# A change to a kernel

A Trainium2 kernel in Tile. Each change is traced through the code before it is run; then its result is given, and at the end why.

## The inputs

From the reference program:

~~~python
D_MODEL = 1024
BATCH = 1
SEQ = 512
DEPTH = 2
D_MIX = D_MODEL
POOL_WIDTH = 256
POOL_WINDOWS = (2, 4, 8, 16)
POOL_GROUP = POOL_WIDTH // len(POOL_WINDOWS)
NSA_HEADS = 8
HEAD_DIM = 64
NSA_WIDTH = NSA_HEADS * HEAD_DIM
NSA_KV_HEADS = 2
NSA_REP = NSA_HEADS // NSA_KV_HEADS
KV_WIDTH = NSA_KV_HEADS * HEAD_DIM
CMP_BLOCK = 32
CMP_STRIDE = 16
CMP_HIDDEN = 128
SLC_BLOCK = 64
SLC_TOP_N = 16
WINDOW = 512
Q_BLOCK = 128
ROPE_THETA = 10000.0
FORCE_BONUS = 1e4
NEG_INF = -1e30
SSM_WIDTH = 256
SSM_GROUP = 16
SSM_GROUPS = SSM_WIDTH // SSM_GROUP
SSM_STATE = 64
DT_MIN = 1e-3
DT_MAX = 1e-1
D_FF = 2816
LN_EPS = 1e-5
ALPHA = (2.0 * DEPTH) ** 0.25
BETA = (8.0 * DEPTH) ** -0.25
IN_COLS = POOL_WIDTH + NSA_WIDTH + 6 * KV_WIDTH + 3 * NSA_HEADS + SSM_WIDTH
SPLITS = (POOL_WIDTH,
          POOL_WIDTH + NSA_WIDTH,
          POOL_WIDTH + NSA_WIDTH + 6 * KV_WIDTH,
          POOL_WIDTH + NSA_WIDTH + 6 * KV_WIDTH + 3 * NSA_HEADS)
~~~

The reference program's inputs, by name, type and shape:

~~~text
x: float32 [1, 512, 1024]
ln_g: float32 [2, 3, 1024]
ln_b: float32 [2, 3, 1024]
ffn1_in: float32 [2, 1024, 5632]
ffn1_out: float32 [2, 2816, 1024]
ffn2_in: float32 [2, 1024, 5632]
ffn2_out: float32 [2, 2816, 1024]
w_in: float32 [2, 1024, 1816]
w_out: float32 [2, 1024, 1024]
pool_w: float32 [2, 4, 64, 64]
pool_scale: float32 [2, 256]
cmp_pe_k: float32 [2, 32, 64]
cmp_pe_v: float32 [2, 32, 64]
cmp_k_w1: float32 [2, 2048, 128]
cmp_k_w2: float32 [2, 128, 64]
cmp_v_w1: float32 [2, 2048, 128]
cmp_v_w2: float32 [2, 128, 64]
ssm_lam_re: float32 [2, 16, 64]
ssm_lam_im: float32 [2, 16, 64]
ssm_log_dt: float32 [2, 16]
ssm_b_re: float32 [2, 16, 64, 16]
ssm_b_im: float32 [2, 16, 64, 16]
ssm_c_re: float32 [2, 16, 16, 64]
ssm_c_im: float32 [2, 16, 16, 64]
ssm_d: float32 [2, 16, 16]
ssm_glu_w: float32 [2, 256, 256]
ssm_glu_b: float32 [2, 256]
~~~

## The kernel

This version passes the check below. Parts that the changes do not touch are left out, as marked.

~~~python
from contextlib import ExitStack
import concourse.bass as bass
import concourse.tile as tile
from concourse import mybir
from concourse._compat import with_exitstack
F32 = mybir.dt.float32
F32R = mybir.dt.float32r
AF = mybir.ActivationFunctionType
ALU = mybir.AluOpType
AX = mybir.AxisListType
PSUM = bass.MemoryType.PSUM
L = 2
SEQ = 512
NT = SEQ // 128
D = 1024
KD = D // 128
FF = 2816
KF = FF // 128
ALPHA = (2.0 * L) ** 0.25
EPS = 1e-5
NEG = -1e30
GELU_C = 0.7978845608028654
GELU_A = 0.044715
EULER = 2.718281828459045
INV_2PI = 0.15915494309189535
MAGIC = 12582912.0
PI2_A = 6.28125
PI2_B = 0.0019340515136718750
PI2_C = 1.2556659146363256e-06
W_SLOT = 1040
CH = 4
NCH = SEQ // CH
CONST_COLS = dict(ident=128, cos=256, sin=256, invw=2, corr=32, row31=1)
MASK_COLS = 256
BLOB_COLS = dict(wp=256, ps=2, gw=512, gb=2,
                 w2k=128, w2v=64, pek=16, pev=16)
PAR_COLS = dict(lr=16, li=16, ldt=16)
def offsets(cols):
    out, at = {}, 0
    for name, n in cols.items():
        out[name] = (at, n)
        at += n
    return out, at
CONST_OFF, CONST_N = offsets(CONST_COLS)
BLOB_OFF, BLOB_N = offsets(BLOB_COLS)
PAR_OFF, PAR_N = offsets(PAR_COLS)
class Weights:
    QUAD = ("x1g", "x1u", "x2g", "x2u", "x4", "x3g", "x3u")
    def __init__(self, nc, stage, split, items, slots):
        self.nc, self.stage, self.split, self.items, self.slots = nc, stage, split, items, slots
        self.loads, self.first = [], []
        for kind, aps in items:
            self.first.append(len(self.loads))
            self.loads += [(ap, n, kind == "raw", i % 2 if kind == "x1g" else 0)
                           for i, (ap, n) in enumerate(aps)]
        self.first.append(len(self.loads))
        self.loaded = {}
        self.n_loaded = 0
        self.ready = {}
        self.n_ready = 0
        self.live = set()
        self.alt = {}
        self.hold = len(items)
        self.raws = self.sums = None
        self.quad = {}
    def load(self, upto):
        while self.n_loaded < min(upto, len(self.loads)):
            i = self.n_loaded
            ap, n, raw, second = self.loads[i]
            if second and self.raws is None:
                break
            self.n_loaded += 1
            if raw:
                continue
            if second:
                t = self.raws.tile([128, 1024], F32, tag="sb", name=f"sb{i}")
            else:
                t = self.stage.tile([128, 1024], F32, tag="st", name=f"st{i}")
            self.nc.sync.dma_start(t[:, :n], ap)
            self.loaded[i] = t
    def parts(self, hi, lo, t):
        self.nc.scalar.activation(hi, t, AF.Copy)
        self.nc.vector.tensor_tensor(lo, t, hi.bitcast(F32), op=ALU.subtract)
    def prep(self):
        nc, i = self.nc, self.n_ready
        kind, aps = self.items[i]
        l0 = self.first[i]
        self.n_ready += 1
        if kind == "raw":
            self.load(l0 + 6)
            t = self.split.tile([128, W_SLOT], F32, tag="wh", name=f"wh{i}")[:, :1024]
            nc.sync.dma_start(t[:, :aps[0][1]], aps[0][0])
            self.live.add(i)
            self.ready[i] = t
            return
        if i in self.alt:
            pool, th, tl = self.alt[i], "u", "u"
            hi, lo = (pool.tile([128, 1024], F32R, tag=g, name=f"{n}{i}") for g, n in ((th, "wh"), (tl, "wl")))
        else:
            self.live.add(i)
            at = slice(0, 1024) if kind == "unit" else slice(W_SLOT - 1024, W_SLOT)
            hi, lo = (self.split.tile([128, W_SLOT], F32R, tag=g, name=f"{g}{i}")[:, at] for g in ("wh", "wl"))
        self.ready[i] = (hi, lo)
        if kind == "unit":
            self.load(l0 + 1)
            t, n = self.loaded.pop(l0), aps[0][1]
            self.parts(hi[:, :n], lo[:, :n], t[:, :n])
            self.load(l0 + 4)
            return
        if kind == "x1g":
            self.load(l0 + 4)
            self.quad = {c: self.loaded.pop(l0 + k) for k, c in enumerate(("ga", "gb", "ua", "ub"))}
        self.quad_item(kind, hi, lo)
        self.load(l0 + 4)
    def quad_item(self, kind, hi, lo):
        ve, po, q = self.nc.vector, self.nc.gpsimd, self.quad
        f, r = slice(0, 512), slice(512, 1024)
        if kind == "x4":
            for h, n in ((f, "gb"), (r, "ub")):
                self.parts(hi[:, h], lo[:, h], q[n][:, r])
            return
        g = kind[2]
        a, b = q[g + "a"], q[g + "b"]
        if kind[:2] == "x1":
            s = self.sums.tile([128, 1024], F32, tag="u", name="sum" + g)
            q[g + "s"] = s
            po.tensor_tensor(s[:, f], b[:, f], b[:, r], op=ALU.add)
            src = a
        elif kind[:2] == "x2":
            src = q[g + "s"]
            ve.tensor_tensor(src[:, r], src[:, f], a[:, f], op=ALU.subtract)
            po.tensor_tensor(b[:, f], a[:, f], b[:, f], op=ALU.subtract)
        else:
            src = b
            ve.tensor_tensor(b[:, r], a[:, r], q[g + "s"][:, r], op=ALU.subtract)
        self.parts(hi, lo, src)
    def pump(self, n=1, full=False):
        for _ in range(n):
            i = self.n_ready
            if i >= min(len(self.items), self.hold):
                break
            if i not in self.alt and len(self.live) >= self.slots - (not full):
                break
            if self.items[i][0] == "x1g" and self.raws is None:
                break
            self.prep()
    def get(self, i):
        while self.n_ready <= i:
            self.prep()
        return self.ready[i]
    def done(self, i, n=1, full=False):
        self.ready.pop(i, None)
        self.live.discard(i)
        self.pump(n, full)
class Trunk:
    def __init__(self, ctx, tc, io, plan):
        self.tc, self.nc, self.io, self.plan = tc, tc.nc, io, plan
        nc = self.nc
        self.const = ctx.enter_context(tc.tile_pool(name="const", bufs=1))
        self.stage = ctx.enter_context(tc.tile_pool(name="stage", bufs=3))
        self.slots = 6
        self.wpool = ctx.enter_context(tc.tile_pool(name="wsplit", bufs=self.slots))
        self.small = ctx.enter_context(tc.tile_pool(name="small", bufs=8))
        self.psum = ctx.enter_context(tc.tile_pool(name="psum", bufs=8, space=PSUM))
        self.n_ps = 0
        self.h = self.const.tile([128, NT, D], F32, name="h")
        prm = ("mag", "cos", "sin", "fr", "fi", "a1r", "a1i", "a2r", "a2i", "a3r", "a3i", "a4r", "a4i")
        self.prm = {n: self.const.tile([128, 16], F32, name="prm_" + n) for n in prm[:2]}
        self.xh = self.const.tile([128, KD, SEQ], F32R, name="xh")
        self.xl = self.const.tile([128, KD, SEQ], F32R, name="xl")
        self.cst = self.const.tile([128, CONST_N], F32, name="cst")
        self.expo = self.const.tile([128, 1], F32, name="expo")
        self.ident_r = self.const.tile([128, 128], F32R, name="ident_r")
        self.mask_r = self.const.tile([128, 128], F32R, name="mask_r")
        self.cmask = self.const.tile([128, NT, 32], F32, name="cmask")
        self.blob = self.const.tile([128, BLOB_N], F32, name="blob")
        self.par = self.const.tile([128, PAR_N], F32, name="par")
        self.bd = self.const.tile([128, 2, 256], F32, name="bd")
        self.hb = self.const.tile([128, 2], F32, name="hb")
        self.prm |= {n: self.const.tile([128, 16], F32, name="prm_" + n) for n in prm[2:]}
        self.unit_at = {}
        self.prepared = False
        self.W = Weights(nc, self.stage, self.wpool, self.weight_items(), self.slots)
    def c(self, name):
        o, n = CONST_OFF[name]
        return self.cst[:, o:o + n]
    def f(self, name):
        o, n = BLOB_OFF[name]
        return self.blob[:, o:o + n]
    def bank(self, name="b"):
        self.n_ps += 1
        return self.psum.tile([128, 512], F32, tag="ps", name=f"{name}{self.n_ps}")
    def weight_items(self):
        io, items = self.io, []
        def add(key, aps, kind="unit"):
            self.unit_at.setdefault(key, len(items))
            items.extend((kind, [(a, a.shape[-1])]) for a in aps)
        for kind, l in self.plan:
            if kind in ("f1", "f2"):
# ... lines 200 to 202 left out
                for j in range(n, KF, 2):
                    at = [io[w_in][l, u] for u in (2 * j, 2 * j + 2, 2 * j + 1, 2 * j + 3)]
                    self.unit_at["quad", kind, l, j] = len(items)
                    items.extend((k, [(a, 1024) for a in at] if k == "x1g" else []) for k in Weights.QUAD)
                self.unit_at["out", kind, l] = len(items)
                add((kind, l), [io[w_out][l, k] for k in range(KF)])
            else:
                key = (kind, l)
                add(key, [io["w_b"][l, u] for u in range(4)] + [io["w_s"][l, u] for u in range(2)]
                    + [io["w_t"][l, u] for u in range(2)])
                add(key, [io["w1k"][l, u] for u in range(2)], "raw")
                add(key, [io["w_c"][l, u, :, :n] for u, n in enumerate((840, 840, 560))])
                add(key, [io["w1v"][l, u] for u in range(2)], "raw")
                add(key, [io["w_a"][l, u] for u in range(4)]
                    + [io["w_out"][l, k] for k in (0, 1, 6, 7, 2, 3, 4, 5)])
        return items
    def start(self):
        nc, io, W = self.nc, self.io, self.W
        st = [W.stage.tile([128, 1024], F32, tag="st", name=f"st{u}") for u in range(2)]
        hi = [W.split.tile([128, W_SLOT], F32R, tag="wh", name=f"wh{u}")[:, :1024] for u in range(2)]
        lo = [W.split.tile([128, W_SLOT], F32R, tag="wl", name=f"wl{u}")[:, :1024] for u in range(2)]
        def parts(h, l, src):
            nc.scalar.activation(h, src, AF.Copy)
            nc.vector.tensor_tensor(l, src, h.bitcast(F32), op=ALU.subtract)
        with self.tc.tile_pool(name="x_in", bufs=8) as xp:
            warm = xp.tile([128, SEQ], mybir.dt.bfloat16, name="warm", bufs=1)
            nc.vector.memset(warm, 0.0)
            ps = self.bank("warm")
            for _ in range(WARM):
                nc.tensor.matmul(ps, lhsT=warm[:, :128], rhs=warm, start=True, stop=True)
            ts = [xp.tile([128, SEQ], F32, tag="xt", name=f"xt{k}") for k in range(KD)]
            def piece(u, c, run):
                if run:
                    parts(hi[u][:, c], lo[u][:, c], st[u][:, c])
                else:
                    nc.sync.dma_start(st[u][:, c], W.loads[u][0][:, c])
            def column(k, run):
                if run:
                    parts(self.xh[:, k], self.xl[:, k], ts[k])
                else:
                    nc.sync.dma_start(ts[k], io["xT"][k])
            a, b = slice(0, 256), slice(256, 1024)
            for run in (False, True):
                piece(0, a, run)
                column(0, run)
                piece(1, a, run)
                column(1, run)
                piece(0, b, run)
                column(2, run)
                piece(1, b, run)
                for k in range(3, KD):
                    column(k, run)
                if not run:
                    W.n_loaded = 2
                    W.load(3)
        for u in range(2):
            W.ready[u] = (hi[u], lo[u])
            W.live.add(u)
        W.n_ready = 2
        nc.gpsimd.memset(self.expo, -0.5)
        nc.gpsimd.memset(self.bd, 0.0)
    def mm3(self, out, ah, al, bh, bl, start, stop, skip=False):
        mm = self.nc.tensor.matmul
        mm(out, lhsT=ah, rhs=bh, start=start, stop=False, skip_group_check=skip)
        mm(out, lhsT=ah, rhs=bl, start=False, stop=False, skip_group_check=skip)
        mm(out, lhsT=al, rhs=bh, start=False, stop=stop, skip_group_check=skip)
    def m_tile(self, u, ps, c0, c1):
        self.m_tiles([u], [ps], c0, c1)
    def m_tiles(self, us, ps, c0, c1):
        ws = [self.W.get(u) for u in us]
        for k in range(KD):
            w = slice(128 * k, 128 * k + 128)
            for (wh, wl), p in zip(ws, ps):
                self.mm3(p[:, c0:c1], wh[:, w], wl[:, w], self.xh[:, k, c0:c1],
                         self.xl[:, k, c0:c1], k == 0, k == KD - 1)
    def norm_a(self, t, ps, scale, eps):
        st = self.norm_stats(t)
        for f in range(2):
            self.norm_sum(t, f, ps, scale)
        for f in range(2):
            self.norm_half(t, f, st)
        return self.norm_end(t, st, eps)
    def norm_stats(self, t):
        return self.small.tile([128, 2, 6], F32, tag="bn", name=f"bn{t}")
    def norm_sum(self, t, f, ps, scale):
        h = self.h[:, t, 512 * f:512 * f + 512]
        self.nc.vector.scalar_tensor_tensor(h, h, scale, ps[f], op0=ALU.mult, op1=ALU.add)
    def norm_half(self, t, f, st):
        self.nc.vector.bn_stats(st[:, f], self.h[:, t, 512 * f:512 * f + 512])
    def norm_end(self, t, st, eps):
        nc = self.nc
        mv = self.small.tile([128, 4], F32, tag="mv", name=f"mv{t}")
        nc.vector.bn_aggr(mv[:, 0:2], st)
        nc.vector.tensor_scalar(mv[:, 2:3], mv[:, 1:2], eps, None, op0=ALU.add)
        nc.gpsimd.tensor_tensor(mv[:, 2:3], mv[:, 2:3], self.expo, op=ALU.pow)
        return mv
    def store(self, t, c):
        self.nc.sync.dma_start(self.io["out"][0, 128 * t:128 * t + 128, c], self.h[:, t, c])
    def norm_b(self, t, mv, c=slice(0, D)):
        nc, h = self.nc, self.h[:, t, c]
        nc.vector.scalar_tensor_tensor(h, h, mv[:, 0:1], self.g[:, c], op0=ALU.subtract, op1=ALU.mult)
        nc.vector.scalar_tensor_tensor(h, h, mv[:, 2:3], self.b[:, c], op0=ALU.mult, op1=ALU.add)
        if self.last:
            self.store(t, c)
    def norm_c(self, t, mv, c):
        nc, po, h = self.nc, self.nc.gpsimd, self.h[:, t, c]
        po.tensor_tensor(mv[:, 3:4], mv[:, 0:1], mv[:, 2:3], op=ALU.mult)
        po.tensor_scalar(mv[:, 3:4], mv[:, 3:4], -1.0, None, op0=ALU.mult)
        nc.scalar.activation(h, h, AF.Identity, scale=mv[:, 2:3], bias=mv[:, 3:4])
        po.tensor_tensor(h, h, self.g[:, c], op=ALU.mult)
        po.tensor_tensor(h, h, self.b[:, c], op=ALU.add)
        self.store(t, c)
    def to_xt(self, t):
        nc = self.nc
        ident = self.c("ident")
        q = slice(128 * t, 128 * t + 128)
        for f in range(2):
            ps = self.bank("tx")
# ... lines 321 to 327 left out
    def load_gb(self, g, b, l, i):
        nc, io = self.nc, self.io
        self.g, self.b = g, b
        nc.sync.dma_start(self.g, io["ln_g"][l, i].partition_broadcast(128))
        nc.sync.dma_start(self.b, io["ln_b"][l, i].partition_broadcast(128))
    def tail_and_head(self, tail, ps, scale, eps, nxt):
        W, last = self.W, self.last
        def norm(t):
            self.norm_b(t, self.norm_a(t, ps[t], scale, eps))
# ... lines 337 to 340 left out
        if last:
            mv = self.norm_a(2, ps[2], scale, eps)
            self.norm_c(2, mv, slice(CUT, D))
            st = self.norm_stats(3)
            for f in range(2):
# ... lines 346 to 348 left out
                if f == 0:
                    self.norm_b(2, mv, slice(0, CUT))
            mv = self.norm_end(3, st, eps)
            for f in range(2):
                self.norm_b(3, mv, slice(512 * f, 512 * f + 512))
            return None
        self.to_xt(0)
# ... lines 356 to 362 left out
        if nxt[0] == "mix":
            hp = [self.bank("b") for _ in range(2)]
            for t in range(2):
                for k, _ in enumerate(self.tokens(u0, 512, 2, t, hp[t])):
                    if k == XT_AT[t]:
                        self.to_xt(2 + t)
            W.pump(2, full=True)
            return hp
        hp = [self.bank("hd") for _ in range(4)]
        for i in range(4):
            self.m_tile(u0 + i, hp[i], 0, 256)
            if i in (1, 2):
                self.to_xt(1 + i)
        W.pump(2, full=True)
        for i in range(4):
            self.m_tile(u0 + i, hp[i], 256, 512)
        return hp
    def project(self, lhs, u0, ks, tail_ks, ps, prefetch=None):
        W, mm = self.W, self.nc.tensor.matmul
        first = ks[0] if ks else tail_ks[0]
        def one(t, k, u, last, fs=(0, 1)):
            ah, al = lhs(k)
            wh, wl = W.get(u)
            q = slice(128 * t, 128 * t + 128)
            for a, w, end in ((ah, wh, False), (ah, wl, False), (al, wh, last)):
                for f in fs:
                    mm(ps[t][f], lhsT=a[:, q], rhs=w[:, 512 * f:512 * f + 512],
                       start=(k == first and a is ah and w is wh), stop=end)
        for i, k in enumerate(ks):
            if prefetch:
                prefetch(i)
            for t in range(NT):
                one(t, k, u0 + i, False)
            W.done(u0 + i, 2 if len(ks) - i <= 6 else 1)
        if prefetch:
            prefetch(len(ks))
        u1 = u0 + len(ks)
        def tail(t, i0, i1, fs=(0, 1)):
            for i in range(i0, i1):
                one(t, tail_ks[i], u1 + i, i == len(tail_ks) - 1, fs)
        return tail
    def ffn(self, kind, l, head, nxt):
        nc, W, u0 = self.nc, self.W, self.unit_at[kind, l]
# ... lines 406 to 408 left out
        with ExitStack() as c:
            ap = c.enter_context(self.tc.tile_pool(name="act", bufs=12 if with_quads else 13))
            e = ExitStack()
            if with_quads:
                tp = e.enter_context(self.tc.tile_pool(name="quads", bufs=1, side="right"))
                W.raws = e.enter_context(self.tc.tile_pool(name="raws", bufs=2, side="right"))
                W.sums = ap
                op = e.enter_context(self.tc.tile_pool(name="outs", bufs=2, side="right"))
            else:
                gb = c.enter_context(self.tc.tile_pool(name="gb", bufs=1))
            for k in range(KF - TAIL, KF):
                W.alt[uo + k] = ap
            acts = []
            first = head is None
            def finish_pair(j, g, u):
                if j % 2 == 0:
                    acts.append(ap.tile([128, 2, SEQ], F32, tag="u", name=f"a{j}"))
                a = acts[-1][:, j % 2]
                nc.scalar.activation(a, g, AF.Silu)
                nc.vector.tensor_tensor(a, a, u, op=ALU.mult)
            steps = iter(())
            if kind == "f1":
                self.s5_ctx = ExitStack()
                self.s5p = self.s5_ctx.enter_context(self.tc.tile_pool(
                    name="s5p", bufs=1, side="right", reuse_waits="tile"))
                steps = self.extras(l, ap)
            if with_quads:
                xs = self.x_sums(tp, ap)
            for j in range(QUADS_FROM if with_quads else KF):
                u = u0 + 2 * j
                if head is not None and j < 2:
                    g, p = head[2 * j], head[2 * j + 1]
                    W.done(u)
                    W.done(u + 1)
                elif head is None and j == 0:
                    g, p = self.bank("g"), self.bank("u")
                    self.m_tiles([u, u + 1], [g, p], 0, SEQ)
# ... lines 446 to 454 left out
                if j == 8:
                    self.load_gb(*(gb.tile([128, D], F32, name=n) for n in ("ln_g", "ln_b")), l, ln_i)
                if first and j == 2:
                    nc.sync.dma_start(self.cst, self.io["const"])
                    nc.sync.dma_start(self.par, self.io["par"])
                if first and 4 <= j < 4 + NT:
                    t = j - 4
                    nc.sync.dma_start(self.h[:, t], self.io["x"][128 * t:128 * t + 128])
                if j >= 3 if first else j >= 1:
                    next(steps, None)
            if with_quads:
                late = None
# ... lines 467 to 469 left out
                e.close()
                W.raws = None
                pp = c.enter_context(self.tc.tile_pool(name="parts", bufs=3, side="right"))
                gb = c.enter_context(self.tc.tile_pool(name="gb", bufs=1, side="right"))
                self.load_gb(*(gb.tile([128, D], F32, name=n) for n in ("ln_g", "ln_b")), l, ln_i)
# ... lines 475 to 477 left out
            def split(k):
                if k >= KF or k in parts:
                    return
                p = pp.tile([128, 2, SEQ], F32R, tag="u", name=f"ap{k}")
                a = acts[k // 2][:, k % 2]
                nc.scalar.activation(p[:, 0], a, AF.Copy)
                nc.vector.tensor_tensor(p[:, 1], a, p[:, 0].bitcast(F32), op=ALU.subtract)
                parts[k] = (p[:, 0], p[:, 1])
            def prefetch(i):
                for k in range(i, min(i + 2, KF)):
                    split(k)
                if i == KF - TAIL:
                    for k in range(KF - TAIL, KF):
                        split(k)
            ps = [[self.bank("o") for _ in range(2)] for _ in range(NT)]
            tail = self.project(lambda k: parts[k], uo, list(range(KF - TAIL)),
                                list(range(KF - TAIL, KF)), ps, prefetch)
            return self.tail_and_head(tail, ps, 2.0 * ALPHA, 4.0 * EPS, nxt)
    def x_sums(self, pool, ap):
        nc, ve, po = self.nc, self.nc.vector, self.nc.gpsimd
        th, tl = (pool.tile([128, 4, 4, 256], F32R, name=n) for n in ("th", "tl"))
        pool.tile([128, 56], F32, name="pad")
        def x(i, j):
            s = slice(4 * i - 4, 4 * i), slice(256 * j - 256, 256 * j)
            return self.xh[:, s[0], s[1]], self.xl[:, s[0], s[1]]
        def f(a):
            return a.bitcast(F32)
        t1, t2, t3, t4, d1, d3 = (ap.tile([128, 4, 256], F32, tag="u", name=n)
                                  for n in ("t1", "t2", "t3", "t4", "d1", "d3"))
        x11, x12, x21, x22 = x(1, 1), x(1, 2), x(2, 1), x(2, 2)
        def sub(eng, o, a, b):
            eng.tensor_tensor(o, a, b, op=ALU.subtract)
        def add(eng, o, a, b):
            eng.tensor_tensor(o, a, b, op=ALU.add)
        def split(i, t):
            nc.scalar.activation(th[:, i], t, AF.Copy)
            sub(ve, tl[:, i], t, f(th[:, i]))
# ... lines 515 to 518 left out
        add(ve, t1, t1, d1)
        split(0, t1)
        sub(ve, t2, f(x22[0]), t1)
        add(ve, t2, t2, f(x22[1]))
        add(po, t3, t3, d3)
        split(1, t2)
        sub(ve, t4, t2, f(x21[0]))
        sub(ve, t4, t4, f(x21[1]))
        split(3, t4)
        split(2, t3)
        t = [(th[:, i], tl[:, i]) for i in range(4)]
        return {1: x11, 2: x21, 3: x22, 4: t[3], 5: t[0], 6: t[1], 7: t[2]}
    def quad(self, u, xs, ap, op, acts, before):
        nc, ve, W = self.nc, self.nc.vector, self.W
        at = {n: u + i for i, n in enumerate(Weights.QUAD)}
        ba, bb, bc, bd = (self.bank(n) for n in ("qa", "qb", "qc", "qd"))
        def product(i, bank, item, half, start):
            xh, xl = xs[i]
            for g in range(2):
                n = item if item == "x4" else item + "gu"[g]
                wh, wl = W.get(at[n])
                o = bank[:, 256 * g:256 * g + 256]
                for k in range(4):
                    w = slice(512 * (g if item == "x4" else half) + 128 * k,
                              512 * (g if item == "x4" else half) + 128 * k + 128)
                    first, last = start and k == 0 and g == 0, k == 3 and g == 1
                    self.mm3(o, wh[:, w], wl[:, w], xh[:, k], xl[:, k], first, last, not start)
                if (i, item) in ((6, "x2"), (2, "x1"), (3, "x3")) or (item == "x4" and g == 1):
                    W.done(at[n], full=True)
        vw = op.tile([128, 2, SEQ], F32, tag="vw", name="vw")
        u2 = op.tile([128, SEQ], F32, tag="u2", name="u2")
# ... lines 550 to 562 left out
        def after():
            a = ap.tile([128, 2, SEQ], F32, tag="u", name="aq")
# ... lines 565 to 568 left out
            ve.tensor_tensor(u2, u2, bc, op=ALU.add)
            g, p = slice(0, 256), slice(256, 512)
            nc.scalar.activation(a[:, 0, g], ba[:, g], AF.Silu)
            nc.scalar.activation(a[:, 1].rearrange("p (i n) -> p i n", i=2), vw[:, :, g], AF.Silu)
# ... lines 573 to 578 left out
    def extras(self, l, ap):
        if ("mix", l) not in self.plan:
            return
        nc, ve, po = self.nc, self.nc.vector, self.nc.gpsimd
        nc.sync.dma_start(self.blob, self.io["blob"][l])
        if not self.prepared:
            self.prepared = True
            mk = ap.tile([128, MASK_COLS], F32, tag="u", name="mk")
# ... lines 587 to 594 left out
    def s5_matrices(self, l, ap):
        nc, ve, po = self.nc, self.nc.vector, self.nc.gpsimd
        s8 = slice(8 * l, 8 * l + 8)
        prm = {n: t[:, s8] for n, t in self.prm.items()}
        sp = self.s5p
        self.er, self.ei, self.gr, self.gi, self.tm, self.tabc, self.tabs = (
            sp.tile([128, 8, 128], F32, name=n) for n in ("er", "ei", "gr", "gi", "tm", "tabc", "tabs"))
        def slot(name):
            return ap.tile([128, 8, 128], F32, tag="u", name=name)
        def cmul(outr, outi, xr, xi, yr, yi, t):
            po.tensor_tensor(outr, xr, yr, op=ALU.mult)
            po.tensor_tensor(t, xi, yi, op=ALU.mult)
            po.tensor_tensor(outr, outr, t, op=ALU.subtract)
            po.tensor_tensor(outi, xr, yi, op=ALU.mult)
            po.tensor_tensor(t, xi, yr, op=ALU.mult)
            po.tensor_tensor(outi, outi, t, op=ALU.add)
        raw = slot("s5raw").rearrange("p a b -> p (a b)")
        nc.sync.dma_start(raw, self.io["s5raw"][l])
        br, bi, cr, ci = (raw[:, 256 * i:256 * i + 256].rearrange("p (j g c) -> p j g c", j=8, g=2)
                          for i in range(4))
        dm = slot("s5d").rearrange("p a b -> p (a b)")[:, :256]
        nc.sync.dma_start(dm, self.io["s5d"][l])
        def wide(a):
            return a.unsqueeze(2).unsqueeze(3).to_broadcast([128, 8, 2, 16])
# ... lines 619 to 622 left out
        def sub(m, s):
            return m.rearrange("p j (g s c) -> p j g s c", g=2, s=CH)[:, :, :, s]
# ... lines 625 to 635 left out
        for j in range(8):
# ... lines 637 to 639 left out
            nc.tensor.matmul(o, lhsT=ebi[:, j], rhs=nfci[:, j].rearrange("p g c -> p (g c)"),
                             start=False, stop=True)
            if j % 2 and j < 7:
                yield
        kks = slot("s5kk").rearrange("p a b -> p (a b)")[:, :256]
# ... lines 645 to 670 left out
        while n < NCH:
            lo, hi = slice(0, n), slice(n, 2 * n)
            cn = tc[:, :, n - 1:n].to_broadcast([128, 8, n])
            sn = ts[:, :, n - 1:n].to_broadcast([128, 8, n])
            cmul(tc[:, :, hi], ts[:, :, hi], tc[:, :, lo], ts[:, :, lo], cn, sn, tmp[:, :, :n])
            n *= 2
    def s5_params(self, ap):
        nc, ve, po = self.nc, self.nc.vector, self.nc.gpsimd
        P = {n: self.par[:, o:o + m] for n, (o, m) in PAR_OFF.items()}
        lr, li, ldt = P["lr"], P["li"], P["ldt"]
        wk = ap.tile([128, 32, 16], F32, tag="u", name="s5p")
        used = [0]
        def tmp():
            used[0] += 1
            return wk[:, used[0] - 1]
        def tt(a, b, op, out=None):
            out = tmp() if out is None else out
            ve.tensor_tensor(out, a, b, op=op)
            return out
        def ts(a, s1, op0, s2=None, op1=None, out=None):
            out = tmp() if out is None else out
            if op1 is None:
                ve.tensor_scalar(out, a, s1, None, op0=op0)
            else:
                ve.tensor_scalar(out, a, s1, s2, op0=op0, op1=op1)
            return out
        def stt(a, s, b, op0, op1, out=None):
            out = tmp() if out is None else out
            ve.scalar_tensor_tensor(out, a, s, b, op0=op0, op1=op1)
            return out
# ... lines 701 to 734 left out
        def cmul(outr, outi, xr, xi, yr, yi):
            tt(xr, yr, ALU.mult, out=x)
            tt(xi, yi, ALU.mult, out=y)
            tt(x, y, ALU.subtract, out=x)
            tt(xr, yi, ALU.mult, out=y)
            tt(xi, yr, ALU.mult, out=outi)
            tt(y, outi, ALU.add, out=outi)
            ve.tensor_copy(outr, x)
# ... lines 743 to 751 left out
    def tokens(self, u0, n, per, t, ps, pump=1):
        q = slice(128 * t, 128 * t + 128)
        for k in range(KD):
            wh, wl = self.W.get(u0 + k // per)
            c = slice(n * (k % per), n * (k % per) + n)
            self.mm3(ps, self.xh[:, k, q], self.xl[:, k, q], wh[:, c], wl[:, c],
                     k == 0, k == KD - 1)
            if t == NT - 1 and (k % per == per - 1 or k == KD - 1):
                self.W.done(u0 + k // per, pump)
            yield
# ... lines 762 to 779 left out
    def pair_t(self, ps, col, src):
        self.nc.tensor.transpose(ps[:, col:col + 128], src.rearrange("p r d -> p (r d)"),
                                 self.c("ident"))
    def k_parts(self, ps, t):
        nc, q = self.nc, slice(128 * t, 128 * t + 128)
        p4 = ps.rearrange("p (b q) -> p b q", b=4)
        nc.scalar.activation(self.kh[:, :, q], p4, AF.Copy)
        nc.vector.tensor_tensor(self.kl[:, :, q], p4, self.kh[:, :, q].bitcast(F32), op=ALU.subtract)
    def q_parts(self, ps, t):
        nc = self.nc
        p3 = ps.rearrange("p (j q) -> p j q", q=128)
        dst = self.qs[t].rearrange("p (j i) q -> p i j q", i=2)
        r = slice(0, 64), slice(64, 128)
        for i in range(2):
            nc.scalar.activation(dst[r[i], i], p3[r[i]], AF.Copy, scale=0.125)
            nc.vector.scalar_tensor_tensor(dst[r[1 - i], i], p3[r[i]], 0.125, dst[r[i], i].bitcast(F32),
                                           op0=ALU.mult, op1=ALU.subtract)
    def c_parts(self, kd, ps, t):
        a, s = 128 * t, 1 if t == 0 else 0
        for g in range(2):
            src = ps[64 * g:64 * g + 64, :128]
            self.nc.scalar.activation(kd[0:64, g, a:a + 128], src, AF.Copy)
            self.nc.scalar.activation(kd[64:128, g, a + s - 1:a + 127], src[:, s:128], AF.Copy)
    def compress_1(self, kd, w1, ps, col):
        for m in range(16):
            self.nc.tensor.matmul(ps[:, col:col + 93], lhsT=w1[m // 8][:, 128 * (m % 8):128 * (m % 8) + 128],
                                  rhs=kd[:, :, 2 * m:2 * m + 481:16],
                                  start=m == 0, stop=m == 15)
    def compress_2(self, pool, hid):
        nc, ve = self.nc, self.nc.vector
        x = pool.tile([128, 2, 62], F32, tag="cx", name="cx")
        w = pool.tile([128, 2, 62], F32, tag="cw", name="cw")
        bias = pool.tile([128, 2], F32, tag="cb", name="cb")
        gl = pool.tile([128, 2, 2, 32], F32, tag="cg", name="cg")
# ... lines 814 to 825 left out
    def gelu_arg(self, x, w):
        nc, ve = self.nc, self.nc.vector
        ve.tensor_tensor(w, x, x, op=ALU.mult)
        ve.tensor_scalar(w, w, GELU_A, 1.0, op0=ALU.mult, op1=ALU.add)
        ve.tensor_tensor(w, w, x, op=ALU.mult)
        nc.scalar.activation(w, w, AF.Tanh, scale=GELU_C)
# ... lines 832 to 842 left out
        hi, lo = self.kc[:, :, 0], self.kc[:, :, 1]
        nc.scalar.activation(hi, k3, AF.Copy, scale=0.5)
        nc.vector.scalar_tensor_tensor(lo, k3, 0.5, hi.bitcast(F32), op0=ALU.mult, op1=ALU.subtract)
# ... lines 846 to 850 left out
    def pool_in(self, hp):
        u = self.slot("pool").rearrange("p (g t) -> p g t", g=2)
        self.nc.gpsimd.memset(u[:, :, 0:16], 0.0)
        for g in range(2):
            self.nc.scalar.activation(u[:, g, 16:528], hp[g], AF.Copy)
        return u
# ... lines 857 to 872 left out
    def pool_out(self, b):
        nc = self.nc
        for g in range(2):
            ps = self.bank("po")
            nc.tensor.matmul(ps, lhsT=self.f("wp")[:, 128 * g:128 * g + 128], rhs=b[:, g, 16:528],
                             start=True, stop=True)
            sc = self.f("ps")[:, g:g + 1]
            nc.scalar.activation(self.xh[:, g], ps, AF.Copy, scale=sc)
            nc.vector.scalar_tensor_tensor(self.xl[:, g], ps, sc, self.xh[:, g].bitcast(F32),
                                           op0=ALU.mult, op1=ALU.subtract)
# ... lines 883 to 885 left out
        def tiles(name):
            return self.slot(name)[:, :1024].rearrange("p (j m) -> p j m", j=8)
        def flat(x):
            return x.rearrange("p j m -> p (j m)")
# ... lines 890 to 917 left out
        hr, hi = tiles("s5hr"), tiles("s5hi")
# ... lines 919 to 988 left out
    def attention(self, pool, ready, fill):
# ... lines 990 to 992 left out
        PC, O, S, P, PT = {}, {}, {}, {}, {}
        def cmp_scores(t):
# ... lines 995 to 999 left out
            st = self.small.tile([128, 3, 8], F32, tag="cst", name=f"cst{t}")
            p = pool.tile([128, 8, 32], F32, tag="pc", name=f"pc{t}")
            s3 = pool.tile([128, 8, 32], F32, tag="sc", name=f"sc{t}", bufs=1)
# ... lines 1003 to 1014 left out
        def cmp_trans(t):
            p = PC[t].rearrange("p h c -> p (h c)")
            ps = self.bank("ct")
            for g in range(2):
                nc.tensor.transpose(ps[:, 128 * g:128 * g + 128], p[:, 128 * g:128 * g + 128], ident)
            pt = pool.tile([128, 2, 128], F32, tag="pct", name=f"pct{t}")
            nc.scalar.activation(pt.rearrange("p g q -> p (g q)"), ps[:, :256], AF.Copy)
            PC[t] = pt
        def scores(x):
            t, hp, b = x
            q, n, g = slice(128 * t, 128 * t + 128), 128 * t + 128, hp // 2
            nm = self.small.tile([128, 2], F32, tag="nm", name="nm")
            sm = self.small.tile([128, 2], F32, tag="sum", name="sum")
            p = pool.tile([128, 2, SEQ], F32, tag="p", name="p", bufs=LAG)
            hs = [2 * hp, 2 * hp + 1]
            on_pe = t < MASK_PE
            if t == 0:
# ... lines 1032 to 1035 left out
                s3 = pool.tile([128, 2, 128], F32, tag="s0", name="s0")
# ... lines 1037 to 1076 left out
        def scale(x):
            t, hp, b = x
            n = 128 * t + 128
            p, sm = P[x]
            ve.reciprocal(sm, sm)
            c = 3 * 2 * hp + 1 + b
            ve.tensor_scalar(p[:, 0, :n], p[:, 0, :n], sm[:, 0:1], gt[:, t, c:c + 1],
                             op0=ALU.mult, op1=ALU.mult)
            nc.gpsimd.tensor_tensor(sm[:, 1:2], sm[:, 1:2], gt[:, t, c + 3:c + 4], op=ALU.mult)
            nc.gpsimd.tensor_tensor(p[:, 1, :n], p[:, 1, :n], sm[:, 1:2].to_broadcast([128, n]),
                                    op=ALU.mult)
        def trans(x):
            t, hp, b = x
            n = 128 * t + 128
            p, _ = P.pop(x)
            pt = pool.tile([128, 2, SEQ], F32, tag="pt", name="pt")
            for i in range(2):
                ps = self.bank("pt")
                for k in range(t + 1):
                    nc.tensor.transpose(ps[:, 128 * k:128 * k + 128], p[:, i, 128 * k:128 * k + 128], ident)
                nc.scalar.activation(pt[:, i, :n], ps[:, :n], AF.Copy)
            PT[x] = pt
        def values(x):
            t, hp, b = x
            g, q = hp // 2, slice(128 * t, 128 * t + 128)
            if hp == 0 and b == 0:
                O[t] = self.bank("o")
            o = O[t][:, 128 * hp:128 * hp + 128]
            if b == 0:
                mm(o, lhsT=self.bd[:, g, 128 * (hp % 2):128 * (hp % 2) + 128], rhs=PC[t][:, g],
                   start=True, stop=False)
            pt = PT.pop(x)
            for k in range(t + 1):
                for i in range(2):
                    mm(o[64 * i:64 * i + 64], lhsT=self.v[:, b, k, 64 * g:64 * g + 64],
                       rhs=pt[:, i, 128 * k:128 * k + 128], start=False,
                       stop=b == 1 and k == t, tile_position=(0, 64 * i))
            if hp == 3 and b == 1:
                o3 = O[t].rearrange("p (h q) -> p h q", q=128)
                nc.scalar.activation(self.xh[:, 2:6, q], o3, AF.Copy)
                ve.tensor_tensor(self.xl[:, 2:6, q], o3, self.xh[:, 2:6, q].bitcast(F32),
                                 op=ALU.subtract)
# ... lines 1119 to 1135 left out
    def mixer(self, l, head, nxt):
        nc, W, tc, io = self.nc, self.W, self.tc, self.io
        u0 = self.unit_at["mix", l]
        with ExitStack() as c:
            mp = c.enter_context(tc.tile_pool(name="mix", bufs=1, reuse_waits="tile"))
            u4 = c.enter_context(tc.tile_pool(name="u4", bufs=8, reuse_waits="tile"))
            self.slot = lambda name: u4.tile([128, 1056], F32, tag="u", name=name)
            self.kk = mp.tile([128, 4, 2, SEQ], F32R, name="kk")
            self.kh, self.kl = self.kk[:, :, 0], self.kk[:, :, 1]
            self.v = mp.tile([128, 2, NT, 128], F32, name="v")
            self.kc = mp.tile([128, 2, 2, 32], F32R, name="kc")
            self.gt = mp.tile([128, NT, 32], F32, name="gt")[:, :, :24]
# ... lines 1148 to 1152 left out
            def bg(n):
                for _ in range(n):
                    next(steps, None)
            late = []
            def flush():
                while late:
                    late.pop(0)[1]()
            def q_t(a, t):
                self.qs[t] = mp.tile([128, 8, 128], F32R, tag="qs", name=f"qs{t}", bufs=2)
                ps = self.bank("qt")
                for j in range(4):
                    self.pair_t(ps, 128 * j, a[:, 2 * j:2 * j + 2])
                self.q_parts(ps, t)
            def a_tile(t):
                ps = self.bank("a")
                yield from self.tokens(ua, 512, 2, t, ps, pump=0)
                a, _ = self.rope(ps, 8, 8, t, nc.gpsimd)
                late.append([4, lambda: q_t(a, t)])
            def granules():
                for t in range(1, NT):
                    yield from a_tile(t)
                self.projected = True
            rest = granules()
            def fill(n=1):
                for _ in range(n):
                    next(rest, None)
                    if late:
                        late[0][0] -= 1
                        if late[0][0] <= 0:
                            late.pop(0)[1]()
            with ExitStack() as e:
                p1 = e.enter_context(tc.tile_pool(name="early", bufs=1))
                kd = {}
                def new_kd(n, eng):
                    kd[n] = p1.tile([128, 3, SEQ], F32, tag="kd", name=f"kd{n}")
                    eng.memset(kd[n][:, 2], 0.0)
                    eng.tensor_copy(kd[n][:, 2, 0:32:2], self.f("pe" + n))
                    eng.memset(kd[n][64:128, :, 511:512], 0.0)
                def k_t(a, r, t):
                    ps = self.bank("kt")
                    for i in range(4):
                        self.pair_t(ps, 128 * i, r[:, i])
                    self.k_parts(ps, t)
                    c_t("k", a[:, :2], t)
                def c_t(n, a, t):
                    ps = self.bank("ct")
                    self.pair_t(ps, 0, a)
                    self.c_parts(kd[n], ps, t)
                def b_end(t, ps):
                    a, r = self.rope(ps, 6, 2, t, nc.vector)
                    nc.scalar.activation(self.v[:, 0, t], ps[:, 384:512], AF.Copy)
                    late.append([0, lambda: k_t(a, r, t)])
# ... lines 1205 to 1209 left out
                def u_rows(i):
                    ps = self.bank("s")
                    self.m_tile(us + i, ps, 0, SEQ)
                    W.done(us + i)
                    nc.scalar.activation(ut[:, i], ps.rearrange("p (m s) -> p s m", s=CH), AF.Copy)
                def u_tokens(i):
                    ps = self.bank("ut")
                    for s in range(CH):
                        nc.tensor.transpose(ps[:, 128 * s:128 * s + 128], ut[:, i, s], self.c("ident"))
                    nc.scalar.activation(
                        utok.rearrange("p (g s c) -> p s g c", g=16, s=CH)[:, :, 8 * i:8 * i + 8],
                        ps.rearrange("p (s g c) -> p s g c", s=CH, g=8), AF.Copy)
# ... lines 1222 to 1245 left out
                for t in range(NT):
# ... lines 1247 to 1256 left out
                    vc = p1.tile([128, 2, 64], F32, tag="vc", name=f"vc{t}", bufs=2)
# ... lines 1258 to 1277 left out
            ap = at.enter_context(tc.tile_pool(name="attn", bufs=2, side="right", reuse_waits="tile"))
            def ready(t):
                while t not in self.qs:
                    fill()
            def during(s):
                fill()
                if s >= 14 and self.projected and pooled:
                    self.pool_out(pooled.pop())
                if s >= 24:
                    W.pump()
                bg(1)
# ... lines 1289 to 1292 left out
            tail = c.enter_context(tc.tile_pool(name="tail", bufs=8, side="right", reuse_waits="tile"))
# ... lines 1294 to 1302 left out
    def run(self):
        self.start()
        head = None
        for i, (kind, l) in enumerate(self.plan):
            nxt = self.plan[i + 1] if i + 1 < len(self.plan) else None
            self.last = nxt is None
            head = self.ffn(kind, l, head, nxt) if kind != "mix" else self.mixer(l, head, nxt)
TAIL = 4
CUT = 640
MASK_PE, LAG = 2, 4
WARM = 8
QUADS_FROM = 4
XT_AT = 7, 5
PLAN = [(k, l) for l in range(L) for k in ("f1", "mix", "f2")]
@with_exitstack
def trunk_kernel(ctx, tc, io, plan=PLAN):
    Trunk(ctx, tc, io, plan).run()
def host_layout(inputs):
# ... lines 1321 to 1328 left out
    def m_tiles(w, starts):
        w = w.reshape(L, KD, 128, -1)
        t = np.stack([w[:, :, :, s:s + 128] for s in starts], 1)
        return t.transpose(0, 1, 3, 2, 4).reshape(L, len(starts), 128, D)
# ... lines 1333 to 1339 left out
    def kv(i):
        return wk[..., 768 + 128 * i:896 + 128 * i]
# ... lines 1342 to 1350 left out
    def put(name, v):
        o, n = CONST_OFF[name]
        cst[:, o:o + n] = v.reshape(128, n)
# ... lines 1354 to 1375 left out
    def field(name):
        o, n = BLOB_OFF[name]
        return blob[:, :, o:o + n]
    raw = np.zeros((L, 4, 2, 64, 8, 2, 16), f32)
# ... lines 1380 to 1410 left out
def kernel(**inputs):
# ... lines 1412 to 1417 left out
    for name, v in host_layout(inputs).items():
        arrays[f"in_{name}"] = v
        io[name] = nc.dram_tensor(f"in_{name}", v.shape, _mybir.dt.from_np(v.dtype),
                                  kind="ExternalInput").ap()
    io["out"] = nc.dram_tensor("out", (1, SEQ, D), F32, kind="ExternalOutput").ap()
# ... lines 1423 to 1427 left out
~~~

## The check

Each version is built for the chip and then run in the instruction-level simulator with its race detector on. The run must end, and the outputs must be finite and agree with the reference within bounds. A version can fail by a data race, a semaphore race, a deadlock, NaN or inf, wrong values, a read of memory that it has not written, or a refusal by the build. The simulator fills memory that was never written with NaN and refuses most reads of bytes that still belong to an earlier tile. Tile gives a tile its slot at its first write; tiles of one tag take their slots in the order in which the code first writes them, while other ready work may be reordered; a deadlock over slots is found when the kernel is built.

## Change 1, to the kernel above

~~~diff
--- before.py
+++ after.py
@@ -27,7 +27,7 @@
 PI2_A = 6.28125
 PI2_B = 0.0019340515136718750
 PI2_C = 1.2556659146363256e-06
-W_SLOT = 1040
+SHIFT = 16
 CH = 4
 NCH = SEQ // CH
 CONST_COLS = dict(ident=128, cos=256, sin=256, invw=2, corr=32, row31=1)
@@ -58,7 +58,9 @@
         self.n_loaded = 0
         self.ready = {}
         self.n_ready = 0
-        self.live = set()
+        self.ring = split.tile([128, 2048 * slots + SHIFT], F32R, name="ring")
+        self.live = {}
+        self.freed = [0] * slots
         self.alt = {}
         self.hold = len(items)
         self.raws = self.sums = None
@@ -78,6 +80,16 @@
                 t = self.stage.tile([128, 1024], F32, tag="st", name=f"st{i}")
             self.nc.sync.dma_start(t[:, :n], ap)
             self.loaded[i] = t
+    def place(self, kind):
+        o = 0 if kind in ("unit", "raw") else SHIFT
+        for s in sorted(range(self.slots), key=lambda s: self.freed[s]):
+            a = 2048 * s + o
+            if all(b + 2048 <= a or a + 2048 <= b for b in self.live.values()):
+                return a
+        return None
+    def take(self, i, a):
+        self.live[i] = a
+        return self.ring[:, a:a + 1024], self.ring[:, a + 1024:a + 2048]
     def parts(self, hi, lo, t):
         self.nc.scalar.activation(hi, t, AF.Copy)
         self.nc.vector.tensor_tensor(lo, t, hi.bitcast(F32), op=ALU.subtract)
@@ -88,18 +100,15 @@
         self.n_ready += 1
         if kind == "raw":
             self.load(l0 + 6)
-            t = self.split.tile([128, W_SLOT], F32, tag="wh", name=f"wh{i}")[:, :1024]
+            t = self.take(i, self.place(kind))[0]
             nc.sync.dma_start(t[:, :aps[0][1]], aps[0][0])
-            self.live.add(i)
             self.ready[i] = t
             return
         if i in self.alt:
             pool, th, tl = self.alt[i], "u", "u"
             hi, lo = (pool.tile([128, 1024], F32R, tag=g, name=f"{n}{i}") for g, n in ((th, "wh"), (tl, "wl")))
         else:
-            self.live.add(i)
-            at = slice(0, 1024) if kind == "unit" else slice(W_SLOT - 1024, W_SLOT)
-            hi, lo = (self.split.tile([128, W_SLOT], F32R, tag=g, name=f"{g}{i}")[:, at] for g in ("wh", "wl"))
+            hi, lo = self.take(i, self.place(kind))
         self.ready[i] = (hi, lo)
         if kind == "unit":
             self.load(l0 + 1)
@@ -141,7 +150,8 @@
                 break
             if i not in self.alt and len(self.live) >= self.slots - (not full):
                 break
-            if self.items[i][0] == "x1g" and self.raws is None:
+            kind = self.items[i][0]
+            if kind == "x1g" and self.raws is None or i not in self.alt and self.place(kind) is None:
                 break
             self.prep()
     def get(self, i):
@@ -150,7 +160,9 @@
         return self.ready[i]
     def done(self, i, n=1, full=False):
         self.ready.pop(i, None)
-        self.live.discard(i)
+        a = self.live.pop(i, None)
+        if a is not None:
+            self.freed[a // 2048] = i + 1
         self.pump(n, full)
 class Trunk:
     def __init__(self, ctx, tc, io, plan):
@@ -159,7 +171,7 @@
         self.const = ctx.enter_context(tc.tile_pool(name="const", bufs=1))
         self.stage = ctx.enter_context(tc.tile_pool(name="stage", bufs=3))
         self.slots = 6
-        self.wpool = ctx.enter_context(tc.tile_pool(name="wsplit", bufs=self.slots))
+        self.wpool = ctx.enter_context(tc.tile_pool(name="wsplit", bufs=1))
         self.small = ctx.enter_context(tc.tile_pool(name="small", bufs=8))
         self.psum = ctx.enter_context(tc.tile_pool(name="psum", bufs=8, space=PSUM))
         self.n_ps = 0
@@ -219,8 +231,7 @@
     def start(self):
         nc, io, W = self.nc, self.io, self.W
         st = [W.stage.tile([128, 1024], F32, tag="st", name=f"st{u}") for u in range(2)]
-        hi = [W.split.tile([128, W_SLOT], F32R, tag="wh", name=f"wh{u}")[:, :1024] for u in range(2)]
-        lo = [W.split.tile([128, W_SLOT], F32R, tag="wl", name=f"wl{u}")[:, :1024] for u in range(2)]
+        hi, lo = zip(*(W.take(u, W.place("unit")) for u in range(2)))
         def parts(h, l, src):
             nc.scalar.activation(h, src, AF.Copy)
             nc.vector.tensor_tensor(l, src, h.bitcast(F32), op=ALU.subtract)
@@ -257,7 +268,6 @@
                     W.load(3)
         for u in range(2):
             W.ready[u] = (hi[u], lo[u])
-            W.live.add(u)
         W.n_ready = 2
         nc.gpsimd.memset(self.expo, -0.5)
         nc.gpsimd.memset(self.bd, 0.0)
~~~

### Trace

1. The diff, hunk by hunk.
 - `W_SLOT = 1040` becomes `SHIFT = 16`.
 - `Weights.__init__`: one tile `ring`, `[128, 2048 * slots + SHIFT]`, F32R, from `split`. `live` becomes a dict of index to column, and `freed` is a new list of six zeros.
 - `place` and `take` are new. They choose a column and return two 1024-column slices of `ring`.
 - `prep`: the raw branch, formerly an F32 tile of tag "wh", now takes `take(...)[0]`. The unit and quad branch takes both slices instead of tiles "wh" and "wl".
 - `pump` also breaks when `place` gives None.
 - `done` pops `live` and writes `freed[a // 2048]`.
 - `wsplit` goes from `bufs=self.slots` to `bufs=1`.
 - `start` takes units 0 and 1 from the ring and drops the later `live.add`.
 No PSUM bank or explicit semaphore is touched.

2. Space. The old pool held 2 tags x 6 x 1040 x 4 = 49920 bytes per partition. The ring is (12288 + 16) x 4 = 49216 bytes. The pool shrinks by 704 bytes, so there is no growth to place.

3. Names and construction order. `place` reads `self.slots`, `self.freed` and `self.live`, all set in `__init__`. `split` is the parameter, which is `self.wpool`, opened before `self.W = Weights(...)`. `W_SLOT` is used in the printed old code only in `prep` and `start`, and both uses are replaced. Nothing is unbound here.

4. `start` by hand. The generator runs `W.take(0, W.place("unit"))`. `freed` is all zeros and the sort is stable, so s=0, a=0 and `live={0:0}`. For unit 1, s=0 gives a=0, which collides (`0+2048 <= 0` is false). s=1 gives a=2048, and `0+2048 <= 2048` holds. Unit 1 gets hi [2048,3072) and lo [3072,4096). `zip(*...)` gives `hi=(hi0,hi1)` and `lo=(lo0,lo1)`, so `hi[u][:, c]` indexes correctly. Bounds hold.

5. Middle trips. Units 0..4 sit at 0, 2048, 4096, 6144 and 8192. `done(0)` sets `freed[0]=1`, and the sort then puts slot 5 (freed 0) ahead of slot 0, so unit 5 goes to 10240. Unit 6 follows in slot 0 once nothing live overlaps [0,2048). The upper end of a shifted item in slot 5 is 10240+16+2048 = 12304, exactly the ring's width. No access is out of bounds.

6. Question: can old readers of a reused column race the new writer? Unit 6's `activation(hi, ...)` writes columns that unit 0's matmuls read. Both are accesses of the one tile `ring`, and the tile framework records read-after-write and write-after-read from the access history. The write waits for those matmuls. `done` is called after the code that issues the reads, for instance `W.done(u0 + i, ...)` after the four `one(t, ...)` calls. The order holds.

7. Question: can a `get` call reach `place(...) = None`, which `take` would slice as `None + 1024`? `pump` is guarded but `get` is not. For a shifted item in slot s the range is [2048s+16, 2048s+2064), which needs slot s and the first 16 columns of slot s+1. When the first quad item is demanded, the unit items before it have been consumed: pairs 0 and 1 by the printed `W.done(u)` and `W.done(u + 1)`, later pairs in lines left out. Among quads only, six shifted places exist, none overlapping another. On return to units, the quad items are released by `W.done(at[n], full=True)` at the four printed conditions. Part of `quad` and `ffn` is left out, so mixed occupancy cannot be counted fully. The printed lines show no None.

8. Operand types for units and quads. `parts` writes `hi` by an ACTIVATE and `lo` by a VectorE subtract, both into F32R as before, and `hi.bitcast(F32)` still works on a slice. The matmuls see F32R on both sides as before. These items are unchanged in type.

9. Operand types for raws. The old line was `self.split.tile([128, W_SLOT], F32, tag="wh", ...)`, and `nc.sync.dma_start` copied float32 to float32. The new line is `t = self.take(i, self.place(kind))[0]`, and `take` returns `self.ring[:, a:a + 1024]`. The ring is declared F32R, and no `bitcast(F32)` stands on that path. The source `aps[0][0]` is `io["w1k"][l, u]` or `io["w1v"][l, u]`, made in `kernel` by `nc.dram_tensor(..., _mybir.dt.from_np(v.dtype), ...)`, while all other weight loads from the same host layout land in F32 tiles. Question: is this copy a cast? The Trainium skill's page "DMA: Bandwidth & Descriptors" says that a float32r source is read as float32, so a float32r destination always casts, and that casting in a DMA belongs to the software path on GpSimd only, enforced at build time. The queue here is `nc.sync`, a hardware-descriptor queue. Whatever float type the source has, this transfer is a cast on a queue that may not cast.

10. Is that line reached? `PLAN` holds ("mix", 0) after ("f1", 0), and `weight_items` adds `w1k` and `w1v` with kind "raw". `prep` must pass through them in index order, since `get(i)` runs `while self.n_ready <= i: self.prep()`, and the `w_a` and `w_out` items follow them. The branch is certain to be traced.

11. Remaining use of the raw item. `compress_1` passes `w1[m // 8][...]` as `lhsT` against `rhs=kd[...]`, and `kd` is F32. Formerly both were F32; now the stationary operand is F32R while the moving one stays F32, unless a left-out mixer line bitcasts it. The Trainium skill does not say how such a pair is treated, and this comes after the DMA in any case.

12. `done` for alt items pops None from `live` and skips `freed`. For a raw it frees its slot by `a // 2048`, which is right for both offsets (for example 2064 // 2048 = 1). These close.

13. Weighing. The ring arithmetic, bounds, capacity and reuse order hold on the printed lines. The certain fault is the first raw load: a sync-queue DMA into a float32r slice. It is met while the kernel is being built, before any simulation, so the forecast is a refusal by the build. The mixed operands of `compress_1` rank second.

Verdict before the run: the build refuses it (chance of passing: 4 in 100).

### Result

The version was refused by the build.

~~~text
ValueError: only gpsimd can initiate dmas that cast (dtypes that differ, or float32r to float32r), but attempted to cast in_=AP(tensor=DRamTensorHandle(name='in_w1k', shape=VecI64([2, 2, 128, 1024]), dtype=dt.float32, base_partition=0, manual_sbuf_range=None, manual_base_name=None, donated_from=None), offset=0, ap=[[1024, 128], [1, 1024]], const_val=None, runtime_checks=(), dep_tracking_offset=None) to out=AP(tensor=Tile(name='ring_95', shape=VecI64([128, 12304]), dtype=dt.float32r, base_partition=0, manual_sbuf_range=None, manual_base_name=None, donated_from=None), offset=6144, ap=[[12304, 128], [1, 1024]], const_val=None, runtime_checks=(), dep_tracking_offset=None)
  line 770, in tokens: self.W.done(u0 + k // per, pump)
  line 166, in done: self.pump(n, full)
  line 156, in pump: self.prep()
  line 104, in prep: nc.sync.dma_start(t[:, :aps[0][1]], aps[0][0])
~~~

## Trying a fix

Step 9 found this fault. The message's input is `in_w1k`, float32; its output is `ring_95`, float32r, offset 6144, slot 3 of the raw branch in `prep`. The slice needs a float32 view before the sync DMA, which also restores the operand type for `compress_1`.

~~~diff
--- before.py
+++ after.py
@@ -101,5 +101,5 @@
         if kind == "raw":
             self.load(l0 + 6)
-            t = self.take(i, self.place(kind))[0]
+            t = self.take(i, self.place(kind))[0].bitcast(F32)
             nc.sync.dma_start(t[:, :aps[0][1]], aps[0][0])
             self.ready[i] = t
~~~

With `bitcast(F32)` both sides of the raw DMA are float32, and `self.ready[i]` again holds the type that `compress_1` received before the change. The ring keeps its size and columns. Two risks remain: the build may object to float32 writes in a tile otherwise used as float32r, and an unguarded `get` may meet `place` giving None, as step 7 left open. The view is used elsewhere for reads, so a pass is more likely than not. Chance of passing: 72 in 100.

The patched version was refused by the build.

~~~text
DOES NOT COMPILE: [INTERNAL_ERROR] [NCC_INLA001] Unhandled exception with message: === BIR verification failed ===
Reason: Instruction output is consumed by FP32r matmult I-172 but is not rounded to FP32r
Instruction: I-2816
Opcode: DMACopy
Instruction Source: (DMACopy: I-2816)Source Kernel "kernel:"File "kernel.py",line 104
Output index: 0
Argument AP:
Access Pattern: [[12304,128],[1,1024]]
Offset: 6144
Memory Location: {ring_95}@SB<0,73984>(128x49216)#Internal DebugInfo: <ring_95||[128, 12304]>
[cut]
~~~

### A second try, on top of the first

The cast refusal is gone; the view removed it without curing the shared tile, and a refusal it hid now shows. The back end's message, cut after its stack lines, names the DMA at line 104, offset 6144 of `ring_95`: its output feeds FP32r matmult I-172 unrounded. The bytes meant are raw weights, but the message's memory location is the whole 128x49216 ring. `mm3` reads the ring as float32r; `wh` raw tiles used to be separate. Every ring write must therefore round. One rounded copy would drop low bits of `w1k` and `w1v`, so each raw goes through a stage tile and `parts` into both halves of its slot. `compress_1` then adds both halves' float32 products. Removing the `raw` skip in `load` supplies the stage tile; separate tiles would need unproven space.

~~~diff
--- before.py
+++ after.py
@@ -73,6 +73,4 @@
                 break
             self.n_loaded += 1
-            if raw:
-                continue
             if second:
                 t = self.raws.tile([128, 1024], F32, tag="sb", name=f"sb{i}")
@@ -100,8 +98,10 @@
         self.n_ready += 1
         if kind == "raw":
-            self.load(l0 + 6)
-            t = self.take(i, self.place(kind))[0].bitcast(F32)
-            nc.sync.dma_start(t[:, :aps[0][1]], aps[0][0])
-            self.ready[i] = t
+            self.load(l0 + 1)
+            a = self.place(kind)
+            hi, lo = self.take(i, a)
+            self.parts(hi, lo, self.loaded.pop(l0))
+            self.load(l0 + 4)
+            self.ready[i] = self.ring[:, a:a + 2048].bitcast(F32)
             return
         if i in self.alt:
@@ -813,7 +813,9 @@
     def compress_1(self, kd, w1, ps, col):
         for m in range(16):
-            self.nc.tensor.matmul(ps[:, col:col + 93], lhsT=w1[m // 8][:, 128 * (m % 8):128 * (m % 8) + 128],
-                                  rhs=kd[:, :, 2 * m:2 * m + 481:16],
-                                  start=m == 0, stop=m == 15)
+            for h in range(2):
+                o = 1024 * h + 128 * (m % 8)
+                self.nc.tensor.matmul(ps[:, col:col + 93], lhsT=w1[m // 8][:, o:o + 128],
+                                      rhs=kd[:, :, 2 * m:2 * m + 481:16],
+                                      start=m == 0 and h == 0, stop=m == 15 and h == 1)
     def compress_2(self, pool, hid):
         nc, ve = self.nc, self.nc.vector
~~~

All printed ring writes now come from `parts` with float32r outputs, so the rounding rule is met. High and low products sum to nearly the old float32 result over 32 matmuls in one group. Stage use stays at three tiles, because `load(l0 + 4)` follows each pop, and no space is added. The risks are a left-out mixer line that expects a 1024-column raw, the changed load order, and `place` giving None in `get`. Passing is still likelier than not. Chance of passing: 73 in 100.

The patched version passed the check.

The run confirms that all three edits together satisfy both build rules and the bounds; the patched version was not run on a chip, and no hunk was tested alone. The patch cures the fault, keeping the ring and its six slots. It gives up the direct raw load and doubles the matmuls of `compress_1` from 16 to 32. Another mend would give the raw branch of `prep` separate `F32` tiles again.

## Why change 1 failed

The first rule comes from the message, and the Trainium skill's "DMA: Bandwidth & Descriptors" agrees: only gpsimd may start a DMA that casts, and a float32r destination always casts. Before change 1, a raw item's own `F32` tile of tag "wh" kept the copy float32 to float32.

The second rule comes from the back end's message: an output that an FP32r matmult consumes must be rounded to FP32r. The message names the whole ring as the memory location, although the raw bytes feed `compress_1` and the float32r matmuls of `mm3` read other items. What I-172 reads is not printed, so it is inferred that the build applies the rule to the whole tile. A float32 view of one slice changes the DMA's type but not the tile that it writes, so it meets the first rule and breaks the second. The separate raw tile had protected these lines from both.

On a chip. The build refuses this version, so no program exists and nothing reaches a chip.

The trace in hindsight. Steps 9 and 10 decided the forecast, and both hold: one matched the raw copy's types to its queue, the other showed that the branch must be traced. The printed shape confirms step 5's width of 12304.

The trace did not look for the rounding rule that lay behind the cast. Step 8 kept the units and quads apart from the raws by type, but the single tile joins them for that rule. Step 11's doubt, an F32R `lhsT` against an F32 `kd`, was not run; in the patched version `compress_1` gets a float32 view.

Steps 6 and 7 rested partly on the framework's tracking and on left-out lines. The first refusal settled neither. The patched version keeps six ring slots and reuses their columns: it passed with the race detector on, and it was built without `take` being handed None, though its raw items now fill both halves of a slot and load in another order.

To carry over. When separate tiles are merged into one buffer of a single dtype, check each DMA that writes into it: a float32r destination makes the copy a cast, which only a gpsimd-issued DMA may do. For a DMA from a kernel input, such as `in_w1k` here, a float32 view of the slice is no way out where float32r matmuls read the same tile, since the build wants the writes rounded: to keep the low bits, split the data by rounding engine writes, or keep it out of that tile.
